# A change to a kernel

A Trainium2 kernel in Tile. Each change is traced through the code before it is run; then its result is given, and at the end why.

## The inputs

From the reference program:

~~~python
D_MODEL = 1024
BATCH = 1
SEQ = 512
DEPTH = 1
N_META = 16
SSM_WIDTH = D_MODEL // 2
SSM_GROUP = 16
SSM_GROUPS = SSM_WIDTH // SSM_GROUP
SSM_STATE = 64
MLSTM_WIDTH = D_MODEL // 2
MLSTM_HEADS = 4
MLSTM_HEAD_DIM = MLSTM_WIDTH // MLSTM_HEADS
MLSTM_CHUNK = 64
QK_CONV = 4
FFN_DIM = 2816
FFN_CONV = 3
NORM_EPS = 1e-6
PAD_LOG_INPUT_GATE = -1e4
IN_WIDTHS = (SSM_WIDTH, MLSTM_WIDTH, MLSTM_WIDTH, MLSTM_WIDTH, MLSTM_WIDTH, MLSTM_HEADS, MLSTM_HEADS, D_MODEL, D_MODEL)
IN_SPLITS = tuple(int(s) for s in np.cumsum(IN_WIDTHS)[:-1])
N_IN = int(sum(IN_WIDTHS))
HEAD_DIM = 64
MEM_LEN = 256
NEG = -1e30
SCALE = HEAD_DIM ** -0.5
A_HEADS = 4
A_CONFIGS = ((128, 1), (512, 4), (2048, 16))
B_HEADS = 4
SB_BLOCK = 128
C_HEADS = 4
C_KV_HEADS = 2
C_WINDOW = 128
D_HEADS = 4
MOBA_BLOCK = 256
MOBA_TOPK = 3
MOBA_QCHUNK = 16
BAND_BLOCK = 128
REL_BUCKETS = 32
REL_MAX_DIST = 2048
A_BIAS_LO = 0
C_BIAS_LO = A_HEADS
D_BIAS_LO = A_HEADS + C_HEADS
X_HEADS = 4
X_HEAD_DIM = 64
def setup_inputs(seed=0):
    out = dict(first_inputs(seed))
    for name, value in second_inputs(seed + 1).items():
        if name != "x":
            out[name + "_2"] = value
    return out
def setup_inputs(seed=0):
    import zlib
    import numpy as np
    out = dict(_drawn_inputs(seed))
    spreads = {}
    factors = {'g_mix_post': 3.23,
     'ssm_lambda_re': 64.0,
     'b_qk_conv': 4.404,
     'g_head_norm': 3.774,
     'g_ffn_pre': 3.265,
     'g_ffn_post': 4.838,
     'b_ffn_conv': 4.753,
     'g_mix_2': 4.73,
     'g_group_2': 5.546,
     'sinks_2': 24.613,
     'g_cross_2': 8.0,
     'g_mem_2': 8.0,
     'g_mlp_2': 4.581,
     'g_final_2': 7.386}
    for name, (base, spread) in spreads.items():
        noise = np.random.default_rng([zlib.crc32(name.encode()), seed]).standard_normal(out[name].shape)
        drawn = base * np.exp(spread * noise) if base else spread * noise
        out[name] = __import__('jax').numpy.asarray(drawn.astype(out[name].dtype))
    for name, factor in factors.items():
        out[name] = (out[name] * factor).astype(out[name].dtype)
    return out
~~~

## The kernel

This version passes the check below. Parts that the changes do not touch are left out, as marked.

~~~python
import math
from contextlib import ExitStack
import numpy as np
import concourse.bass as bass
import concourse.tile as tile
from concourse import mybir
from concourse._compat import with_exitstack
from concourse.masks import make_identity
FT = mybir.dt.float32
FR = mybir.dt.float32r
AF = mybir.ActivationFunctionType
OP = mybir.AluOpType
# ... lines 13 to 15 left out
P = 128
DM = 1024
KT = DM // P
SEQ = 512
NM = 16
L = SEQ + NM
# ... lines 22 to 40 left out
TAIL = [(T0, 258), (T0 + 258, 256)]
HALF = [(NM, 256), (NM + 256, 256)]
WHOLE = [(NM, SEQ)]
# ... lines 44 to 54 left out
class Net:
    def __init__(self, ctx, tc, I, out, dump=None):
        self.ctx, self.tc, self.nc, self.I, self.out = ctx, tc, tc.nc, I, out
# ... lines 58 to 62 left out
        self.wst = ent("wst", 3)
        self.whi = ent("whi", 3)
# ... lines 65 to 73 left out
        self.ones = c.tile([P, P], FT, name="ones")
        nc.vector.memset(self.ones, 1.0)
        self.ones2 = c.tile([P, 2], FR, name="ones2")
        nc.vector.tensor_copy(self.ones2, self.ones[:, 0:2])
# ... lines 78 to 82 left out
        nc.gpsimd.affine_select(self.tri, self.ones, pattern=[[1, P]], compare_op=OP.is_ge, fill=0.0, base=0,
# ... lines 84 to 87 left out
    def split(self, hi, lo, src, gain=None):
        nc = self.nc
        if gain is None:
            nc.scalar.activation(hi, src, AF.Copy)
            nc.vector.tensor_tensor(lo, src, hi.bitcast(FT), OP.subtract)
        else:
            nc.scalar.activation(hi, src, AF.Copy, scale=gain)
            nc.vector.scalar_tensor_tensor(lo, src, gain, hi.bitcast(FT), OP.mult, OP.subtract)
    def weights(self, src, shape, own=None, ready=None):
# ... lines 97 to 100 left out
        if ready is not None:
            hi, lo = ((own or p).tile([P, 1024], FR, name=name) for p, name in ((self.whi, "whi"), (self.wlo, "wlo")))
# ... lines 103 to 105 left out
        st = self.wst.tile([P, 1024], FT, name="wst")
        nc.sync.dma_start(st[:, 0:n] if len(src.shape) == 2 else st[:, 0:n].rearrange("p (k c) -> p k c", k=src.shape[1]),
                          src)
        hi, lo = ((own or self.whi).tile([P, 1024], FR, name="whi"), (own or self.wlo).tile([P, 1024], FR, name="wlo"))
# ... lines 110 to 112 left out
    def split_early(self, pool, key, src):
        nc = self.nc
        d = self.ready[key] = self.dram.tile([2, P, 1024], FT, name=f"ready{len(self.ready)}")
        st = pool.tile([P, 1024], FT, name="pst")
        nc.gpsimd.dma_start(st, src)
        hi, lo = pool.tile([P, 1024], FR, name="phi"), st.bitcast(FR)
        self.split(hi, lo, st)
# ... lines 120 to 131 left out
        for (t0, n) in ranges:
# ... lines 133 to 136 left out
    def product(self, src, ranges, evac, m=P, after=None, own=None):
        nc = self.nc
        st = {}
        def load():
# ... lines 141 to 156 left out
        return load, pieces + ([after] if after else [])
# ... lines 158 to 167 left out
    def chain(self, jobs, last=None):
        loads = [job[0] for job in jobs] + [last]
        res = []
        for i, (_, pieces) in enumerate(jobs):
            nxt = loads[i + 1]
            res.append((lambda p=pieces[0], nxt=nxt: (nxt(), p())) if nxt else pieces[0])
            res += pieces[1:]
        return loads[0], res
# ... lines 176 to 182 left out
    def next_input(self, act=None, extra=None, more=1):
        act = act or self.act
        self.xh = [act.tile([P, L], FR, name=f"xh{k}") for k in range(KT)]
        self.xl = [act.tile([P, L], FR, name=f"xl{k}") for k in range(KT)]
# ... lines 187 to 191 left out
    def split_x(self, k, gname, t0, n):
        x = self.x[k][:, t0:t0 + n]
        self.split(self.xh[k][:, t0:t0 + n], self.xl[k][:, t0:t0 + n], x, self.p(gname, k))
# ... lines 195 to 198 left out
    def add_square(self, accs, x, k):
# ... lines 200 to 202 left out
        if k < len(accs):
            nc.scalar.activation(acc, x, AF.Square)
            return
        for c in range(0, n, 264):
            w = min(264, n - c)
            sq = self.nrm.tile([P, 264], FT, name="sq", bufs=2)[:, 0:w]
            nc.scalar.activation(sq, x[:, c:c + w], AF.Square)
            (nc.vector if k % len(accs) else nc.gpsimd).tensor_tensor(acc[:, c:c + w], acc[:, c:c + w], sq, OP.add)
    def rstd(self, *a, **kw):
        for _ in self.rstd_steps(*a, **kw):
            pass
        return self.r
    def rstd_wide(self, out, accs, t, width=DM, bank=None, late=False):
# ... lines 216 to 219 left out
        for j, acc in enumerate(accs):
            mm = nc.tensor.matmul(ps, self.ones, acc, start=j == 0, stop=j == len(accs) - 1)
# ... lines 222 to 230 left out
    def rstd_steps(self, pool, out, accs, n, width=DM, tag="rsr"):
# ... lines 232 to 237 left out
        for j, acc in enumerate(accs):
            for i in range(g):
                nc.tensor.matmul(ps[0:w, i:i + 1], acc[:, i * w:(i + 1) * w], self.ones[:, 0:1], start=i == j == 0,
# ... lines 241 to 250 left out
        if out is not None:
            yield
# ... lines 253 to 257 left out
    def ssm_setup(self, pool, tmp):
# ... lines 259 to 263 left out
        sg = pool.tile([P, 2], FT, name="sg")
        V.memset(sg[0:64, 0:1], 1.0)
        V.memset(sg[64:128, 0:1], -1.0)
        V.memset(sg[0:64, 1:2], -1.0)
        V.memset(sg[64:128, 1:2], 1.0)
        pos, neg = sg[:, 0:1], sg[:, 1:2]
# ... lines 270 to 291 left out
        yield
# ... lines 293 to 320 left out
        for at in (1, 2, 4):
            n = at
            cmul(pr[:, at + 1:at + 1 + n, :], pi[:, at + 1:at + 1 + n, :], pr[:, 1:1 + n, :], pi[:, 1:1 + n, :],
                 pr[:, at, :], pi[:, at, :], n)
# ... lines 325 to 375 left out
        for tr, ti, e in ((lor, loi, 3), (hir, hii, 6)):
            V.memset(tr[:, 0, :], 1.0)
            V.memset(ti[:, 0, :], 0.0)
            for n, at in ((1, e), (2, e + 1), (4, e + 2)):
                cmul(tr[:, n:2 * n, :], ti[:, n:2 * n, :], tr[:, 0:n, :], ti[:, 0:n, :], er[at], ei[at], n)
# ... lines 381 to 385 left out
    def ssm_tile(self, ft, ud, out):
# ... lines 387 to 391 left out
        for half in range(2):
# ... lines 393 to 400 left out
            yield
        kv = self.kd[g0:g0 + n].rearrange("g h x -> h g x")
        for half in range(2):
# ... lines 404 to 413 left out
            yield
# ... lines 415 to 417 left out
        for half in range(2):
# ... lines 419 to 427 left out
            yield
# ... lines 429 to 432 left out
        mt = self.ssmp.tile([P, n, 128], FT, name="mt")
        for j in range(TC):
            o = 16 + 16 * (TC - 1 - j)
            nc.sync.dma_start(mt[j * HG:(j + 1) * HG], kv[:, :, o:o + 128])
        yield
# ... lines 438 to 440 left out
        for b in range(2):
# ... lines 442 to 455 left out
            yield
# ... lines 457 to 467 left out
            yield
# ... lines 469 to 474 left out
            yield
# ... lines 476 to 479 left out
            yield
            yp = self.ptr.tile([P, 512], FT, name="tr")[:, 0:GB * NC].rearrange("p (g c) -> p g c", g=GB)
            for j in range(GB):
                g = b * GB + j
                nc.tensor.matmul(yp[:, j, :], mt[:, g, :], u[:, g, :], start=j == 0, stop=False)
# ... lines 485 to 487 left out
            yield
# ... lines 489 to 491 left out
        yield
        c0 = math.sqrt(2.0 / math.pi)
        th = self.ssmt.tile([P, TC, NC], FT, name="u")
        nc.scalar.activation(th, yv, AF.Square)
# ... lines 496 to 499 left out
    def gate_rows(self, pool):
        nc = self.nc
        V = nc.vector
        g8 = self.ring.tile([P, L], FT, name="r12")
        rows = []
        for i in range(2):
            t = self.ring.tile([P, L], FT, name=f"r{13 + i}")
# ... lines 507 to 512 left out
    def gate_scans(self, pool, g8, li, zf):
# ... lines 514 to 519 left out
        sp = self.ring.tile([P, L], FT, name="r15")
# ... lines 521 to 541 left out
        a = self.gate_sums
        ac = pool.tile([P, 5, 4], FT, name="acol")
        for i in range(5):
            s0, ns = (0, NM) if i == 0 else (NM + P * (i - 1), P)
            ps = self.ptr.tile([P, 512], FT, name="tr")
            nc.tensor.transpose(ps[0:ns, 0:P], a[:, s0:s0 + ns], self.ident)
            V.tensor_copy(ac[0:ns, i, :], ps[0:ns, 0:P:32])
        self.acol = ac
    def mlstm_inputs(self, h, raws, ins):
        nc = self.nc
        V = nc.vector
        for which, key in ((0, "q"), (1, "k")):
            raw = raws[which]
            ci = 4 * which + h
            acc = self.hp.tile([P, L], FT, name="cacc")
            nc.scalar.activation(acc, raw, AF.Identity, scale=self.p("w_qk", 4 * ci + 3), bias=self.p("b_qk", ci))
            for j in (2, 1, 0):
                d = 3 - j
                V.scalar_tensor_tensor(acc[:, d:L], raw[:, 0:L - d], self.p("w_qk", 4 * ci + j), acc[:, d:L], OP.mult,
                                       OP.add)
            yield
            s = self.hp.tile([P, L], FT, name="csil")
            nc.scalar.activation(s, acc, AF.Tanh, scale=0.5)
            V.scalar_tensor_tensor(s, s, 1.0, acc, OP.add, OP.mult)
            ins[key] = [self.hq.tile([P, L], FR, name=key + x) for x in "hl"]
            self.split(*ins[key], s, 0.5 if which == 0 else 0.5 * 128 ** -0.5)
            yield
        vf = raws[2]
        vh, vl = ins["v"] = [self.hv.tile([P, 5, P], FR, name=n) for n in ("vh", "vl")]
        ps = self.ptr.tile([P, 512], FT, name="tr")
        nc.tensor.transpose(ps[0:NM, 0:P], vf[:, 0:NM], self.ident)
        self.split(vh[0:NM, 0, :], vl[0:NM, 0, :], ps[0:NM, 0:P])
        yield
        ps = self.ptr.tile([P, 512], FT, name="tr")
        for i in range(4):
            nc.tensor.transpose(ps[:, i * P:(i + 1) * P], vf[:, NM + i * P:NM + (i + 1) * P], self.ident)
        self.split(vh[:, 1:5, :].rearrange("p a b -> p (a b)"), vl[:, 1:5, :].rearrange("p a b -> p (a b)"), ps)
        yield
        so = raws[3][:, T0:L]
        nc.scalar.activation(so, so, AF.Tanh, scale=0.5)
        ins["o"] = raws[3]
        ins["m"] = ins["mrow"]
    def decay_row(self, h, ins):
        t = ins["mrow"] = self.hp.tile([P, L], FT, name=f"nmb{h % 2}")
        row = self.nmd[h]
        self.nc.sync.dma_start(t, bass.AP(tensor=row.tensor, offset=row.offset, ap=[[0, P], [1, L]]))
    def mlstm_units(self, h, ins, yb):
        nc = self.nc
        V = nc.vector
        r0 = 32 * h
        row = self.rows[r0:r0 + 1, :]
        st = {}
        def unit(t0, n, bi, blocks):
            (qh, ql), (kh, kl), (vh, vl) = ins["q"], ins["k"], ins["v"]
            i, s0, ns = blocks[bi]
            ts = max(t0, s0)
            w = t0 + n - ts
            off = ts - t0
            last = bi == len(blocks) - 1
            sp = self.pst.tile([P, 512], FT, name="st")
            self.mm3(sp[0:ns, 0:w], [(kh[:, s0:s0 + ns], kl[:, s0:s0 + ns], qh[:, ts:ts + w], ql[:, ts:ts + w])])
            dt = self.hm.tile([P, 258], FT, name="dt")
            V.tensor_scalar(dt[0:ns, 0:w], ins["m"][0:ns, ts:ts + w], self.acol[0:ns, i, h:h + 1], 0.0, OP.add, OP.min)
            nc.scalar.activation(dt[0:ns, 0:w], dt[0:ns, 0:w], AF.Exp)
            if s0 + ns > ts:
                o, m = ts - s0, s0 + ns - ts
                nc.gpsimd.tensor_tensor(dt[0:ns, 0:m], dt[0:ns, 0:m], self.tri[0:ns, o:o + m], OP.mult)
            yield
            V.tensor_tensor(dt[0:ns, 0:w], sp[0:ns, 0:w], dt[0:ns, 0:w], OP.mult)
            sh, sl = (self.hm.tile([P, 258], FR, name=x) for x in ("sh", "sl"))
            self.split(sh[0:ns, 0:w], sl[0:ns, 0:w], dt[0:ns, 0:w])
            yield
            if bi == 0:
                st["num"] = self.pacc.tile([P, 512], FT, name="num")
                st["den"] = self.pacc.tile([P, 512], FT, name="den")
            num, den = st["num"], st["den"]
            self.mm3(num[:, off:n], [(vh[0:ns, i, :], vl[0:ns, i, :], sh[0:ns, 0:w], sl[0:ns, 0:w])],
                     start=bi == 0, stop=last)
            nc.tensor.matmul(den[0:2, off:n], self.ones2[0:ns], sh[0:ns, 0:w], start=bi == 0, stop=False)
            nc.tensor.matmul(den[0:2, off:n], self.ones2[0:ns], sl[0:ns, 0:w], start=False, stop=last)
            if not last:
                return
            sq = self.hm.tile([P, 258], FT, name="sqn")
            nc.scalar.activation(yb[:, t0:t0 + n], num[:, 0:n], AF.Copy, scale=self.p("g_head", h))
            nc.scalar.activation(row[:, t0:t0 + n], den[0:1, 0:n], AF.Square)
            nc.scalar.activation(sq[:, 0:n], num[:, 0:n], AF.Square)
            yield
            V.tensor_tensor(row[:, t0:t0 + n], row[:, t0:t0 + n], self.e2[r0:r0 + 1, t0:t0 + n], OP.max)
            y = yb[:, t0:t0 + n]
            V.scalar_tensor_tensor(y, ins["o"][:, t0:t0 + n], 1.0, y, OP.add, OP.mult)
            ss = self.pst.tile([P, 512], FT, name="st")
            nc.tensor.matmul(ss[0:1, 0:n], self.ones[:, 0:1], sq[:, 0:n], start=True, stop=True)
            V.scalar_tensor_tensor(row[:, t0:t0 + n], row[:, t0:t0 + n], EPS * P, ss[0:1, 0:n], OP.mult, OP.add)
        res = []
        for (t0, n) in TAIL:
            blocks = [(0, 0, NM)] + [(i, NM + P * (i - 1), P) for i in range(1, 5) if NM + P * (i - 1) < t0 + n]
            res += [unit(t0, n, bi, blocks) for bi in range(len(blocks))]
        return res
    def mixer(self):
        nc, tc = self.nc, self.tc
        V = nc.vector
        I = self.I
        with ExitStack() as es:
            mx = self.pool(es, "mx")
            self.ring = self.pool(es, "ring")
            self.yab = self.pool(es, "yab")
            self.negm, self.e2, self.rows = (mx.tile([P, L], FT, name=n) for n in ("negm", "e2", "rows"))
            V.memset(self.rows, 1.0)
            yas = [self.yab.tile([P, L], FT, name=f"ya{f}") for f in range(4)]
            sgs = [self.pool(es, "sgp")] * 4
            sga = [sgs[0].tile([P, LQ], FT, name=f"sga{f}") for f in range(4)]
            raws = {}
            def raw(i, h):
                t = raws[i, h] = self.ring.tile([P, L], FT, name=f"r{4 * h + i}")
                return self.product(I["w_in"][4 + 4 * i + h], FULL, lambda ps, t0, n: V.tensor_tensor(
                    t[:, t0:t0 + n], ps, self.rs[:, t0:t0 + n], OP.mult))
            def gate(f, out):
                def ev(ps, t0, n):
                    o = out()[:, t0 - T0:t0 - T0 + n]
                    V.tensor_tensor(o, ps, self.rs[:, t0:t0 + n], OP.mult)
                    nc.scalar.activation(o, o, AF.Tanh, scale=0.5)
                return self.product(I["w_in"][f], TAIL, ev)
            with ExitStack() as e2:
                self.ptr = self.pool(e2, "ptr", 2, PS)
                self.pmx = self.pool(e2, "pmx", 3, PS)
                ss = self.pool(e2, "ss")
                uds = []
                with tc.tile_pool(name="tmp0", bufs=1, side="right", reuse_waits="tile") as tmp:
                    self.next_input(extra=tmp, more=3)
                    rs = self.rs
                    def inputs(ft):
                        u = tmp.tile([P, TC, NC], FT, name="u", bufs=2)
                        uv = u.rearrange("p j c -> p c j")
                        ud = self.dram.tile([TC, P, NC], FT, name=f"ud{ft}")
                        uds.append(ud)
                        return self.product(
                            I["w_in"][ft], FULL,
                            lambda ps, t0, n: V.tensor_tensor(
                                uv[:, t0 // TC:(t0 + n) // TC, :], ps.rearrange("p (c j) -> p c j", j=TC),
                                rs[:, t0:t0 + n].rearrange("p (c j) -> p c j", j=TC), OP.mult),
                            after=lambda: nc.sync.dma_start(ud.rearrange("j p c -> p j c"), u))
                    jobs = [inputs(ft) for ft in range(4)]
                    jobs[0][0]()
                    load, pieces = self.chain([(lambda: None, jobs[0][1]), (lambda: None, jobs[1][1])] + jobs[2:])
                    setup = self.ssm_setup(ss, tmp)
                    next(setup)
                    self.x = [tmp.tile([P, L], FT, name=f"x{k}") for k in range(KT)]
                    for k in range(KT):
                        if k == 1:
                            jobs[1][0]()
                        nc.sync.dma_start(self.x[k], I["x"][:, k, :])
                    for k in range(KT):
                        self.split(self.xh[k], self.xl[k], self.x[k], self.p("g_mix_pre", k))
                    early = [0, 1, 3, 4, 7, 8, 10, 11, 14, 15]
                    for i in early:
                        pieces[i]()
                    for k in range(KT):
                        self.add_square(self.nacc, self.x[k], k)
                    self.log_exp_tables()
                    for (t0, n) in FULL:
                        known = self.rstd_wide(rs[:, t0:t0 + n], [a[:, t0:t0 + n] for a in self.nacc],
                                               tmp.tile([P, 264], FT, name=f"rw{t0}"),
                                               bank=self.ptr.tile([P, 512], FT, name="tr"), late=True)
                    for i, piece in enumerate(pieces):
                        if i not in early:
                            piece()
                    with tc.issue_after(known.ins):
                        for _ in setup:
                            pass
                self.ssmp = self.pool(e2, "ssmp", 2)
                self.ssmt = self.pool(e2, "ssmt")
                load, fill = self.chain([self.gate_rows(mx)] + [raw(i, h) for h in range(4) for i in range(4)] + [
                    gate(20 + f, lambda f=f: sga[f]) for f in range(4)])
                load()
                fill.insert(25, lambda: self.gate_columns(mx))
                first = 14
                for piece in fill[:first]:
                    piece()
                steps = []
                for ft in range(4):
                    steps += [self.ssm_tile(ft, uds[ft], yas[ft])] + [None] * 8
                self.weave([(steps + [None] * 8, fill[first:])])
                self.pmx = None
            sgp = self.pool(es, "sgp2")
            sgs += [sgp] * 4
            sga += [sgp.tile([P, LQ], FT, name=f"sga{f}") for f in range(4, KT)]
            mt = self.pool(es, "mtmp", 2)
            self.ybp = self.pool(es, "ybp")
            ybs = [self.ybp.tile([P, L], FT, name=f"yb{h}") for h in range(4)]
            gb = {}
            def gate_b(f):
                if f not in gb:
                    gb[f] = self.ring.tile([P, L], FT, name=f"r{f}")[:, 0:LQ]
                return gb[f]
            with ExitStack() as e2:
                self.ptr = self.pool(e2, "ptr", 1, PS)
                self.pst = self.pool(e2, "pst", 2, PS)
                self.pacc = self.pool(e2, "pacc", 1, PS)
                self.third = 3
                self.hp = self.pool(e2, "hp")
                self.hq = self.pool(e2, "hq", 2)
                self.hv = self.pool(e2, "hv", 2)
                self.hm = self.pool(e2, "hm", 2)
                ins = [{} for h in range(4)]
                prep = lambda h: self.mlstm_inputs(h, [raws[i, h] for i in range(4)], ins[h])
                gates = [gate(20 + f, lambda f=f: sga[f]) for f in range(4, KT)] + [
                    gate(28 + f, lambda f=f: gate_b(f)) for f in range(KT)]
                a2, b2 = [], []
                def pairs():
                    new = [self.act.tile([P, L], FR, name=f"{n}{k}") for k in range(KT) for n in ("xh", "xl")]
                    for f in range(4):
                        a2.append((new[2 * f], new[2 * f + 1]))
                        b2.append((new[2 * f + 8], new[2 * f + 9]))
                pre, glu = self.glu_jobs(yas, a2, sgp, mt)
                load, fill = self.chain(gates + glu)
                nglu = sum(len(p) for _, p in glu)
                fill[-nglu:-nglu] = pre + [pairs]
                load()
                for h in range(2):
                    self.decay_row(h, ins[h])
                for _ in prep(0):
                    pass
                units = []
                def prepare(h):
                    if h > 1:
                        self.decay_row(h, ins[h])
                    yield from prep(h)
                for h in range(4):
                    us = self.mlstm_units(h, ins[h], ybs[h])
                    units += ([prepare(h + 1)] if h < 3 else []) + us
                self.weave([(units, fill)])
                row = self.rows[:, T0:L]
                mg = []
                load, branch = self.branches(mg, sga, gb, a2, b2)
                for f in range(3):
                    load(f)
                nc.scalar.activation(row, row, AF.Ln, scale=1.0 / P)
                nc.scalar.activation(row, row, AF.Exp, scale=-0.5)
                for f in range(3):
                    branch(f, 0)
                for h in range(4):
                    for (t0, n) in TAIL:
                        ps = self.pst.tile([P, 512], FT, name="st")[:, 0:n]
                        nc.tensor.matmul(ps, self.ident[:, 32 * h:32 * h + 1].to_broadcast([P, P]),
                                         self.rows[:, t0:t0 + n], start=True, stop=True)
                        y = ybs[h][:, t0:t0 + n]
                        V.tensor_tensor(y, y, ps, OP.mult)
                        self.split(b2[h][0][:, t0:t0 + n], b2[h][1][:, t0:t0 + n], y, 0.5)
            if self.dump:
                for h in range(4):
                    self.dump("ya", h, yas[h])
                    self.dump("yb", h, ybs[h])
            self.third = 0
            self.pmx = self.pool(es, "pmx2", 3, PS)
            for f, i in [(0, 1)] + [fi for f in range(1, KT) for fi in ((f, 1), (f + 2, 0)) if fi[0] < KT]:
                branch(f, i)
            jobs = self.merge(self.pool(es, "memp"), mt, yas, ybs, mg, sgs)
        self.ffn(*jobs)
    def pool(self, es, name, bufs=1, space=None, side=None):
        kw = {"reuse_waits": "tile"}
        if space is not None:
            kw["space"] = space
        if side is not None:
            kw["side"] = side
        return es.enter_context(self.tc.tile_pool(name=name, bufs=bufs, **kw))
    def glu_jobs(self, yas, a2, sgp, mt):
        nc = self.nc
        st = {}
        names = [f"r{i}" for i in range(8, 15)]
        def first(f):
            pair = [self.ring.tile([P, L], FR, name=names.pop(0)) if names else
                    sgp.tile([P, L], FR, name="a1") for _ in range(2)]
            st[f] = pair
            self.split(pair[0][:, T0:L], pair[1][:, T0:L], yas[f][:, T0:L], 0.5)
        def load(i):
            st["w", i] = self.weights(self.I["w_glu"][i], (4, 256))
        def part(f, t0, n):
            ps = self.product_bank()
            self.mm3(ps[:, 0:n], self.terms(st["w", f // 2], (f % 2) * P, [st[i] for i in range(4)], t0, n, 4))
            sg = mt.tile([P, 258], FT, name="sg")[:, 0:n]
            nc.scalar.activation(sg, ps[:, 0:n], AF.Tanh, scale=0.5)
            nc.vector.scalar_tensor_tensor(sg, sg, 1.0, yas[f][:, t0:t0 + n], OP.add, OP.mult)
            self.split(a2[f][0][:, t0:t0 + n], a2[f][1][:, t0:t0 + n], sg, 0.25)
        pre = [lambda f=f: first(f) for f in range(4)]
        return pre, [(lambda i=i: load(i), [lambda f=f, r=r: part(f, *r) for f in (2 * i, 2 * i + 1) for r in TAIL])
                     for i in range(2)]
    def branches(self, mg, sga, gb, a2, b2):
        nc = self.nc
        V = nc.vector
        I = self.I
        free = [8, 9, 10, 11, 12, 13, 14, 15, 0, 1, 2, 3, 4, 5, 6, 7]
        ws = {}
        def branch(f, i):
            if f not in ws:
                load(f)
            wh, wl = ws[f]
            if i:
                mg.append([self.ring.tile([P, L], FR, name=f"r{j}") for j in free[2 * f:2 * f + 2]])
            for (t0, n) in TAIL:
                gs = (sga[f][:, t0 - T0:t0 - T0 + n], gb[f][:, t0 - T0:t0 - T0 + n])
                ps = self.product_bank()
                self.mm3(ps[:, 0:n], self.terms((wh[:, 4 * i:4 * i + 4], wl[:, 4 * i:4 * i + 4]), 0, (a2, b2)[i],
                                                t0, n, 4))
                V.scalar_tensor_tensor(gs[i], gs[i], 1.0, ps[:, 0:n], OP.add, OP.mult)
                if i:
                    nc.gpsimd.tensor_tensor(gs[0], gs[0], gs[1], OP.add)
                    self.split(mg[f][0][:, t0:t0 + n], mg[f][1][:, t0:t0 + n], gs[0], 0.5)
        def load(f):
            ws[f] = self.weights(I["w_ab"][f], (8, P))
        return load, branch
    def merge(self, mem, mt, yas, ybs, mg, sgs):
        nc = self.nc
        V = nc.vector
        I = self.I
        self.xp = self.pool(self.ctx, "xp", side="right")
        self.load_x(self.xp, I["x"], [nc.sync])
        self.bias_rows(mt)
        self.log_exp_tables()
        self.next_input()
        yo = [sgs[f].tile([P, LQ], FT, name=f"sga{f}") for f in range(KT)]
        memory = self.memory_input(mem)
        steps = memory
        for i, (t0, n) in enumerate(TAIL):
            acc = mt.tile([P, 258], FT, name="acc")[:, 0:n]
            for f in range(KT):
                w = self.weights(I["w_out"][f], (8, P))
                ps = self.product_bank()
                self.mm3(ps[:, 0:n], self.terms(w, 0, mg, t0, n, KT))
                accs = self.out_tile(mt, ps[:, 0:n], yo[f][:, t0 - T0:t0 - T0 + n], acc, f, "g_mix_post", KT - 1)
                for _ in range(2 if i == 0 or f > 4 else 1):
                    next(steps, None)
            for _ in steps:
                pass
            steps = self.post_norm(mt, [y[:, t0 - T0:t0 - T0 + n] for y in yo], accs, t0, n, "g_ffn_pre",
                                   self.product_bank)
        e2 = ExitStack()
        jobs = self.ffn_jobs(e2)
        load, early = self.chain(self.memory_keys(mem), jobs[0][0])
        early.insert(0, load)
        jobs[0] = (lambda: None, jobs[0][1])
        rest = []
        for load, pieces in jobs[0:3]:
            early += [load] + pieces[0:3]
            rest += pieces[3:]
        load, pieces = self.chain(jobs[3:])
        rest = [load] + rest + pieces
        for h in range(12):
            rest.insert(12 * h + 12, lambda h=h: self.bias_lines(h))
        self.zip_steps(steps, early)
        self.pmx = None
        return e2, rest
    def zip_steps(self, steps, fill):
        n, done = 12, 0
        for i in range(n):
            if next(steps, self) is self:
                break
            upto = len(fill) * (i + 1) // n
            for job in fill[done:upto]:
                job()
            done = upto
        for _ in steps:
            pass
        for job in fill[done:]:
            job()
        return ()
    def terms(self, w, c0, ys, t0, n, kt, k0=0, m=P):
        wh, wl = w
        return [(wh[:, k, c0:c0 + m], wl[:, k, c0:c0 + m], ys[k0 + k][0][:, t0:t0 + n], ys[k0 + k][1][:, t0:t0 + n])
                for k in range(kt)]
    def out_tile(self, pool, ps, y, acc, f, gname, apart=None):
        nc = self.nc
        nc.scalar.activation(y, ps, AF.Copy, scale=self.p(gname, f))
        if f == 0:
            nc.scalar.activation(acc, ps, AF.Square)
        else:
            sq = pool.tile([P, 258], FT, name="osq")[:, 0:ps.shape[-1]]
            nc.scalar.activation(sq, ps, AF.Square)
            if f == apart:
                return [acc, sq]
            nc.gpsimd.tensor_tensor(acc, acc, sq, OP.add)
    def post_norm(self, pool, ys, accs, t0, n, gnext, bank=None):
# ... lines 923 to 925 left out
        yield
        for k in range(KT):
# ... lines 928 to 931 left out
            yield
        yield from self.rstd_steps(self.nrm, self.rs[:, t0:t0 + n], [a[:, t0:t0 + n] for a in self.nacc], n,
                                   tag=f"rc{t0}")
        self.rcol[t0] = self.r
    def ffn_jobs(self, e2):
        nc = self.nc
        V = nc.vector
        I = self.I
# ... lines 940 to 942 left out
        for f in range(NFF):
# ... lines 944 to 961 left out
            def end(t=t, f=f):
                hi, lo = (self.fp.tile([P, SEQ], FR, name=f"h{x}{f}") for x in "hl")
                V.tensor_tensor(t["u"], t["u"], t["c"], OP.mult)
                self.split(hi, lo, t["u"])
                self.hid.append((hi, lo))
            jobs.append(self.product(I["w_gate"][f], TAIL, gate, after=conv))
            jobs.append(self.product(I["w_up"][f], HALF if f < 2 else WHOLE, up, after=end))
        return jobs
    def ffn(self, e2, rest):
        nc = self.nc
        I = self.I
        with ExitStack() as es:
            self.fp = self.pool(es, "fp")
            self.hid = hid = []
            with ExitStack() as e3:
                self.pmx = self.pool(e3, "pmx3", 3, PS)
                pool = self.pool(e3, "pre")
# ... lines 979 to 1006 left out
    def bias_rows(self, mt):
# ... lines 1008 to 1010 left out
        rel = mt.tile([32, 12], FT, name="rel", bufs=1)
# ... lines 1012 to 1022 left out
    def bias_lines(self, h):
        row = self.gd[h]
        self.nc.sync.dma_start(self.ed[h], bass.AP(tensor=row.tensor, offset=row.offset, ap=[[0, P], [1, 640]]))
# ... lines 1026 to 1028 left out
    def stack_q(self, qn, n=SEQ):
        nc = self.nc
        out = []
        for j in range(2):
            r, o = slice(64 * j, 64 * j + 64), slice(64 - 64 * j, 128 - 64 * j)
            qs = self.qk.tile([P, n], FR, name="qs")
# ... lines 1035 to 1038 left out
    def stack_k(self, kn):
        nc = self.nc
        out = []
        for j in range(2):
            r, o = slice(64 * j, 64 * j + 64), slice(64 - 64 * j, 128 - 64 * j)
            kh, kl = (self.qk.tile([P, SEQ], FR, name=t) for t in ("kh", "kl"))
# ... lines 1045 to 1050 left out
    def softmax_units(self, q, ks, v, vc, y, yr, window, bias=None, sink=None, keys=SEQ, tag=lambda pair: pair,
# ... lines 1052 to 1056 left out
        st = {}
        def unit(ti):
            pair, i = divmod(ti, 2)
            wins = [window(2 * pair + n) for n in range(2)]
# ... lines 1061 to 1067 left out
            qs, q0 = q(pair)
# ... lines 1069 to 1071 left out
            p = self.at.tile([P, keys], FT, name="e")[:, 0:w]
            nm, den = (self.at.tile([P, 1], FT, name=n) for n in ("nm", "den"))
# ... lines 1074 to 1077 left out
            else:
                V.tensor_reduce(nm, ps[:, 0:w], AX.X, OP.max, negate=True)
                nc.scalar.activation(p, ps[:, 0:w], AF.Exp, bias=nm, accum_out=den)
            yield
            if bias is not None:
                nc.scalar.activation(p, p, AF.Exp, scale=-1.0, bias=nm, accum_out=den)
            if sink is not None:
                e = self.at.tile([P, 1], FT, name="es")
                nc.scalar.activation(e, sink[0], AF.Exp, bias=nm)
                V.tensor_tensor(den, den, e, OP.add)
            V.reciprocal(den, den)
            V.tensor_scalar(p, p, den, None, OP.mult)
            yield
# ... lines 1091 to 1093 left out
            yield
            if i == 0:
                n = wins[1][1] - f0
                k = tag(pair)
                full = 1280 if k and keys == SEQ else 512
                st["p"] = [self.ap.tile([P, full], FR, name=f"{t}{k}")[:, 0:256 * n].rearrange(
# ... lines 1100 to 1102 left out
            at = (slice(None), slice(k0 - f0, k1 - f0), slice(i * P, (i + 1) * P))
            self.split(pth[at], ptl[at], src)
            if i == 0:
                return
            yield
            yp = self.ptr.tile([P, 512], FT, name="tr")
            (a0, a1), (b0, b1) = wins
            both = [j for j in range(nkt) if a0 <= j < a1 and b0 <= j < b1]
            jobs = [(j, 0, 256) for j in both]
            jobs += [(j, 0, P) for j in range(a0, a1) if j not in both]
# ... lines 1113 to 1117 left out
            nc.scalar.activation(y[yr, pair * 256:pair * 256 + 256], yp[0:64, 0:256], AF.Copy)
        return [unit(i) for i in range(4)]
    def stick_units(self, q, ks, v, vc, y, yr):
# ... lines 1121 to 1123 left out
        st = {}
        def unit(i):
            if i == 3:
                st["s"] = [self.ap.tile([P, 1280], FR, name=t) for t in ("pth1", "ptl1")]
# ... lines 1128 to 1134 left out
            e = self.at.tile([P, 512], FT, name="e")[:, 0:w]
# ... lines 1136 to 1138 left out
            yield
            V.scalar_tensor_tensor(e, z[:, 0:w], 0.0, e, OP.max, OP.add)
            G.tensor_tensor(e[:, 0:P], e[:, 0:P], self.strict, OP.mult)
            self.split(*st[i], e)
            yield
# ... lines 1144 to 1149 left out
            a = self.at.tile([P, 512], FT, name="e")[:, 0:w]
# ... lines 1151 to 1155 left out
            yield
            ah, al = (self.ap.tile([P, SEQ], FR, name=n)[:, 0:w] for n in ("pth0", "ptl0"))
            V.tensor_copy(ah, a)
            V.tensor_tensor(al, a, ah.bitcast(FT), OP.subtract)
            yield
# ... lines 1161 to 1169 left out
    def weave(self, sets):
# ... lines 1171 to 1176 left out
        for gens, fill in sets:
            gens = list(gens() if callable(gens) else gens)
            done = 0
            for n, g in enumerate(gens):
# ... lines 1181 to 1185 left out
                upto = len(fill) * (n + 1) // len(gens)
                for job in fill[done:upto]:
# ... lines 1188 to 1192 left out
    def hybrid(self):
        nc = self.nc
        V = nc.vector
        I = self.I
        with ExitStack() as es:
# ... lines 1198 to 1211 left out
            nc.gpsimd.affine_select(self.strict, self.ones, pattern=[[1, P]], compare_op=OP.is_gt, fill=0.0, base=0,
                                    channel_multiplier=-1)
            lower = c.tile([P, P], FT, name="lower")
            nc.gpsimd.affine_select(lower, self.ones, pattern=[[-1, P]], compare_op=OP.is_ge, fill=0.0, base=0,
                                    channel_multiplier=1)
            self.ntri = c.tile([P, P], FR, name="ntri")
            V.tensor_scalar(self.ntri, lower, -1.0, None, OP.mult)
            self.nones = c.tile([P, P], FR, name="nones")
            V.tensor_scalar(self.nones, self.ones, -1.0, None, OP.mult)
# ... lines 1221 to 1224 left out
            def pair(f, scale, then, ranges=WHOLE, own=None):
                st = {}
                def load():
# ... lines 1228 to 1247 left out
                return load, jobs + [lambda: then(st["t"])]
            def queries(name, j, ranges=WHOLE, own=None):
                return pair({"A": 0, "B": 6, "C": 12, "D": 16}[name] + j, 0.125,
                            lambda t: boxes[name].update({("q", j): self.stack_q(t)}), ranges, own)
            def keys(name, j, ranges=WHOLE, own=None):
                if name == "C":
                    return pair(14, 1.0, lambda t: boxes["C"].update({("k", 0): self.stack_k(t)}))
                return pair({"A": 2, "B": 8, "D": 18}[name] + j, 1.0,
                            lambda t: boxes[name].update({("k", j): self.stack_k(t)}), ranges, own)
            def new_v(name):
                pool = self.vx if name == "D" else self.vp
                boxes[name]["v"] = tuple(pool.tile([P, 4, 256], FR, name=n) for n in ("v2h", "v2l"))
                return boxes[name]["v"]
            def values(name):
                if name == "C":
                    def then(vf):
# ... lines 1264 to 1267 left out
                        self.split(vh[:, :, 0:P], vl[:, :, 0:P], pt.rearrange("p (a b) -> p a b", a=4))
                    return pair(15, 1.0, then)
                ws = []
                def load():
# ... lines 1272 to 1274 left out
                def tile_(t):
# ... lines 1276 to 1281 left out
                    self.split(vh[:, t, :], vl[:, t, :], ps[:, 0:256], col[:, t % 2:t % 2 + 1])
                return load, [lambda t=t: tile_(t) for t in range(4)]
            def finish(g):
# ... lines 1285 to 1289 left out
                for k in (2 * g, 2 * g + 1):
                    V.scalar_tensor_tensor(ys[k], ys[k], self.p("g_group_2", k), r, OP.mult, OP.mult)
                    out[k] = pieces(k)
                    self.split(*out[k], ys[k])
            pieces = lambda k: [self.act.tile([P, L], FR, name=f"{n}{k}")[:, 0:SEQ] for n in ("xh", "xl")]
            def finish_band(t0, n):
                s = slice(t0 - NM, t0 - NM + n)
                sq = [self.at.tile([P, SEQ], FT, name="e")[:, 0:n] for k in (4, 5)]
                for k in (4, 5):
                    nc.scalar.activation(sq[k - 4], ys[k][:, s], AF.Square)
                    if out[k] is None:
                        out[k] = pieces(k)
                r = self.at.tile([P, SEQ], FT, name="e")[:, 0:n]
                self.rstd_wide(r, sq, self.at.tile([P, SEQ], FT, name="e"), 256)
                for k in (4, 5):
                    y = ys[k][:, s]
                    V.scalar_tensor_tensor(y, y, self.p("g_group_2", k), r, OP.mult, OP.mult)
                    self.split(out[k][0][:, s], out[k][1][:, s], y)
            causal = lambda i: (0, i + 1)
            band = lambda i: (max(0, i - 1), i + 1)
            def heads(name, j):
                def gens():
                    box = boxes[name]
                    g = "ABCD".index(name)
                    if name == "C":
                        yield from band_heads(j)
                        return
                    for i in range(2):
                        h = 2 * j + i
                        y, yr, q = ys[2 * g + j], slice(64 * i, 64 * i + 64), box["q", j][i]
                        if name == "B":
                            yield from self.stick_units(q, box["k", j][i], box["v"], 64 * h, y, yr)
                            continue
                        e = self.bias_tile({"A": 0, "D": 8}[name] + h)
                        yield from self.softmax_units(lambda pair, q=q: (q, 256 * pair), box["k", j][i], box["v"],
                                                      64 * h, y, yr, causal, e)
                return gens
            def band_heads(pair):
                box = boxes["C"]
                if pair == 0:
                    for j in range(2):
                        ys[4 + j] = bt.tile([P, SEQ], FT, name="qkn")
                    for h in range(4):
                        j, i = divmod(h, 2)
                        q = box["q", j][i]
                        box["u", h] = self.softmax_units(
                            lambda pair, q=q: (q, 256 * pair), box["k", 0][j], box["v"], 64 * j, ys[4 + j],
                            slice(64 * i, 64 * i + 64), band, self.bias_tile(4 + h),
                            (self.par[:, sk + h:sk + h + 1], nsink[:, h:h + 1]),
                            tag=lambda pair, h=h: 1 if pair else h % 2, again=True)
                for h in range(4):
                    yield from box["u", h][2 * pair:2 * pair + 2]
            def project_out(f):
                st = {}
                def load():
# ... lines 1345 to 1351 left out
                return load, [make]
# ... lines 1353 to 1364 left out
            flat = [job for _, jobs in plan for job in jobs]
# ... lines 1366 to 1380 left out
            fill = expand(plan[0][1])
            early = [0, 1] + [7 * i + n for i in range(3) for n in (4, 5, 6)]
            self.zip_steps(self.steps, [fill[i] for i in early])
            self.tail.close()
            for i, job in enumerate(fill):
# ... lines 1386 to 1388 left out
            self.at = self.pool(e2, "at", 6)
# ... lines 1390 to 1398 left out
    def memory_input(self, mp):
# ... lines 1400 to 1404 left out
        for k in range(KT):
            mem = mp.tile([P, MEM], FT, name="mem", bufs=2)
            nc.sync.dma_start(mem, self.I["mem"][:, k, :])
            if k % 2 == 0:
                pair = [p.tile([P, L], FR, name=f"{n}{k // 2}") for n, p in (("ya", self.yab), ("yb", self.ybp))]
            for m, t in zip((mh, ml), pair):
                m.append(t[:, MEM * (k % 2):MEM * (k % 2) + MEM])
            self.split(mh[k], ml[k], mem, self.p("g_mem_2", k))
            self.add_square(macc, mem, k)
            yield
        yield from self.rstd_steps(mp, rm, macc, MEM)
        self.mcol = self.r
    def memory_keys(self, mp):
        I = self.I
# ... lines 1419 to 1422 left out
        def keys(f):
            st = {}
            def load():
                st["w"] = self.weights(I["w_xk"][f], (8, P))
            def make():
# ... lines 1428 to 1431 left out
                ks = [mp.tile([P, MEM], FR, name=t) for t in ("kh", "kl")]
                self.split(*ks, kn)
# ... lines 1434 to 1436 left out
            return load, [make]
        v = [mp.tile([P, 2, 256], FR, name=n) for n in ("vh", "vl")]
        ws = []
        def load():
            ws.extend(self.weights(I["w_xv"][c], (4, 256)) for c in range(2))
        def values(t):
# ... lines 1443 to 1446 left out
            self.split(v[0][:, t, :], v[1][:, t, :], ps[:, 0:256], self.mcol[:, t:t + 1])
# ... lines 1448 to 1450 left out
        return [keys(0), keys(1), (load, [lambda t=t: values(t) for t in range(2)])]
    def memory_load(self, pool):
        k = pool.tile([P, 8, MEM], FR, name="xk")
        v = pool.tile([P, 4, 256], FR, name="xv")
# ... lines 1455 to 1458 left out
    def cross(self, es, out):
        nc = self.nc
        V = nc.vector
        I = self.I
# ... lines 1463 to 1469 left out
        self.at = self.pool(es, "at3", 4)
# ... lines 1471 to 1476 left out
        def rest(i):
            def load():
# ... lines 1479 to 1489 left out
            return load, [[lambda f=f, h=h: make(f, *h) for f in (2 * i, 2 * i + 1)] for h in HALF]
# ... lines 1491 to 1499 left out
        def split_o(t0, n):
            s = slice(t0 - NM, t0 - NM + n)
            os_[t0] = [[cp.tile([P, 256], FR, name=f"o{x}{f}") for x in "hl"] for f in range(2)]
            for f in range(2):
                self.split(*os_[t0][f], o[f][:, s])
# ... lines 1505 to 1535 left out
        for h in range(4):
            q = lambda pair, h=h: (qs[HALF[pair][0], h // 2][h % 2], 0)
            units.append(self.softmax_units(q, kss[h], v, 64 * h, o[h // 2], slice(64 * (h % 2), 64 * (h % 2) + 64),
                                            lambda i: (0, 2), keys=MEM, tag=lambda pair, h=h: h % 2))
        by_pair = [[units[h][2 * pair + i] for h in range(4) for i in range(2)] for pair in range(2)]
# ... lines 1541 to 1549 left out
        fill = iter(mups[1][1][0:3])
        for f in range(KT):
            outputs(f, *B)
            next(fill, lambda: None)()
        self.factors(*B)
        for _, pieces in mups:
            for piece in pieces[3:6]:
                piece()
    def mlp_up(self, f, pool, tmp, ranges, own=None):
        nc = self.nc
        pair = []
        def ev(ps, t0, n):
            s = slice(t0 - NM, t0 - NM + n)
            if not pair:
                pair.extend(pool.tile([P, SEQ], FR, name=f"h{x}{f % 16}") for x in "hl")
                self.hid.append(pair)
# ... lines 1566 to 1568 left out
            self.split(pair[0][:, s], pair[1][:, s], r)
        return self.product(self.I["w_mup"][f], ranges, ev, own=own)
    def mlp(self):
        nc = self.nc
        V = nc.vector
        I = self.I
        with ExitStack() as es:
# ... lines 1576 to 1578 left out
            mt = self.pool(es, "mlpt", 2)
            rs = self.rs[:, NM:L]
            r2 = mp.tile([P, SEQ], FT, name="r2")
# ... lines 1582 to 1585 left out
            def finish(s, squares, n):
                r = fp.tile([P, n], FT, name="r", bufs=2)
                self.rstd_wide(r, squares, fp.tile([P, 256], FT, name="rw"))
                yield
# ... lines 1590 to 1593 left out
            for grp in range(2):
                if grp:
                    self.hid = []
                ups = [self.mlp_up(grp * 16 + f, self.me if f < 2 else mp, mt, WHOLE)
                       for f in range(len(self.hid), 16)]
                load, pieces = self.chain(ups)
                load()
# ... lines 1601 to 1603 left out
                for f in range(KT):
# ... lines 1605 to 1607 left out
                    for (t0, n) in HALF if last else WHOLE:
# ... lines 1609 to 1618 left out
                        t = mt.tile([P, SEQ], FT, name="dn")[:, 0:n]
# ... lines 1620 to 1623 left out
                        if last:
                            nc.scalar.activation(t, x, AF.Square)
# ... lines 1626 to 1629 left out
            for g in finals:
                for _ in g:
                    pass
@with_exitstack
def block_kernel(ctx, tc, I, out, dump=None):
# ... lines 1635 to 1671 left out
    by = np.arange(SEQ).reshape(4, 8, HG).transpose(0, 2, 1).reshape(-1)
# ... lines 1673 to 1742 left out
~~~

## The check

Each version is built for the chip and then run in the instruction-level simulator with its race detector on. The run must end, and the outputs must be finite and agree with the reference within bounds. A version can fail by a data race, a semaphore race, a deadlock, NaN or inf, wrong values, a read of memory that it has not written, or a refusal by the build. The simulator fills memory that was never written with NaN and refuses most reads of bytes that still belong to an earlier tile. Tile gives a tile its slot at its first write; tiles of one tag take their slots in the order in which the code first writes them, while other ready work may be reordered; a deadlock over slots is found when the kernel is built.

## Change 1, to the kernel above

~~~diff
--- before.py
+++ after.py
@@ -752,10 +752,12 @@
                     for f in range(4):
                         a2.append((new[2 * f], new[2 * f + 1]))
                         b2.append((new[2 * f + 8], new[2 * f + 9]))
-                pre, glu = self.glu_jobs(yas, a2, sgp, mt)
-                load, fill = self.chain(gates + glu)
-                nglu = sum(len(p) for _, p in glu)
-                fill[-nglu:-nglu] = pre + [pairs]
+                pre, glu, post = self.glu_jobs(yas, a2, mt)
+                ahead = 10
+                load, fill = self.chain(gates[0:ahead] + glu + gates[ahead:])
+                at = sum(len(p) for _, p in gates[0:ahead])
+                fill[at:at] = pre
+                fill += [pairs] + post
                 load()
                 for h in range(2):
                     self.decay_row(h, ins[h])
@@ -804,13 +806,11 @@
         if side is not None:
             kw["side"] = side
         return es.enter_context(self.tc.tile_pool(name=name, bufs=bufs, **kw))
-    def glu_jobs(self, yas, a2, sgp, mt):
+    def glu_jobs(self, yas, a2, mt):
         nc = self.nc
         st = {}
-        names = [f"r{i}" for i in range(8, 15)]
         def first(f):
-            pair = [self.ring.tile([P, L], FR, name=names.pop(0)) if names else
-                    sgp.tile([P, L], FR, name="a1") for _ in range(2)]
+            pair = [self.ring.tile([P, L], FR, name=f"r{i}") for i in (2 * f, 2 * f + 1)]
             st[f] = pair
             self.split(pair[0][:, T0:L], pair[1][:, T0:L], yas[f][:, T0:L], 0.5)
         def load(i):
@@ -820,11 +820,13 @@
             self.mm3(ps[:, 0:n], self.terms(st["w", f // 2], (f % 2) * P, [st[i] for i in range(4)], t0, n, 4))
             sg = mt.tile([P, 258], FT, name="sg")[:, 0:n]
             nc.scalar.activation(sg, ps[:, 0:n], AF.Tanh, scale=0.5)
-            nc.vector.scalar_tensor_tensor(sg, sg, 1.0, yas[f][:, t0:t0 + n], OP.add, OP.mult)
-            self.split(a2[f][0][:, t0:t0 + n], a2[f][1][:, t0:t0 + n], sg, 0.25)
+            y = yas[f][:, t0:t0 + n]
+            nc.vector.scalar_tensor_tensor(y, sg, 1.0, y, OP.add, OP.mult)
+        def halves(f, t0, n):
+            self.split(a2[f][0][:, t0:t0 + n], a2[f][1][:, t0:t0 + n], yas[f][:, t0:t0 + n], 0.25)
         pre = [lambda f=f: first(f) for f in range(4)]
         return pre, [(lambda i=i: load(i), [lambda f=f, r=r: part(f, *r) for f in (2 * i, 2 * i + 1) for r in TAIL])
-                     for i in range(2)]
+                     for i in range(2)], [lambda f=f, r=r: halves(f, *r) for r in TAIL for f in range(4)]
     def branches(self, mg, sga, gb, a2, b2):
         nc = self.nc
         V = nc.vector
~~~

### Trace

**Step 1. The hunks in order.**
- `mixer`: `glu_jobs` now returns three lists and loses `sgp`. The job chain becomes `gates[0:10] + glu + gates[10:]`. `pre` goes in at index `at`, and `pairs` and `post` go at the end of `fill`.
- `glu_jobs` head: `names` (r8 to r14) and the `a1` tile in `sgp` are gone. `first(f)` takes ring tags `r{2f}` and `r{2f+1}`.
- `part`: the product goes back into `yas[f]` in place of `sg`, and the split into `a2` leaves.
- `halves`: a new function that does that split from `yas[f]`. The return gains a list of 8 such lambdas.

**Step 2. Do the lists fit together?** `chain` emits every piece of each job in order and folds the next job's load into the first piece of the current one. With `ahead = 10`, `at` is the number of pieces in the first ten gate jobs, so `fill[at]` is the first piece of `glu[0]`. Inserting the four `pre` lambdas there puts them after all pieces of those ten gates and before the first `part`. `glu[0]`'s weights load runs inside the first piece of `gates[9]`, and `st["w", 0]` is set before `part` reads it. `load(1)` runs in `glu[0]`'s first piece, likewise in time. The return expression is a 3-tuple and the caller unpacks three. This closes.

**Step 3. Is `a2` filled before it is indexed?** `halves` indexes `a2[f]` when called. `fill += [pairs] + post` runs `pairs` first, and `pairs` appends four entries to `a2` and four to `b2`. `part` no longer touches `a2`. `branches` is called after the weave, so both lists are full by then. This closes on the `fill +=` line.

**Step 4. Does writing `yas[f]` in place destroy an operand?** `part(0, ...)` overwrites `yas[0]` while `part(1..3)` still need the full GLU input. Their matmuls take `[st[i] for i in range(4)]`, the split copies, and `first(f)` made all four copies before any `part`. The elementwise factor of `part(f, t0, n)` is only `yas[f][:, t0:t0 + n]`. TAIL is (T0, 258) and (T0+258, 256), so its ranges are disjoint and each is scaled once. `halves` applies 0.25 to (tanh+1)·y, as the old split did. The operands are fp32 SBUF tiles on VectorE with output and second input identical, so there is no shifted overlap. The values are right if the schedule exists.

**Step 5. Which ring tiles are live where `first` runs?** `raw(i, h)` writes tag `r{4h+i}`: head 0 holds r0 to r3 and head 1 holds r4 to r7. `gates` is four jobs `gate(20 + f, ...)` for f = 4 to 7, which write `sga`, followed by eight jobs `gate(28 + f, lambda f=f: gate_b(f))` for f = 0 to 7. So `gates[0:10]` is the four `sga` jobs plus the b-gates f = 0 to 5.

Each b-gate's evacuation calls `out()`, which is `gate_b(f)`, and that executes `self.ring.tile([P, L], FT, name=f"r{f}")`. When index `at` is reached, the second tiles of tags r0 to r5 have therefore been made and written by `V.tensor_tensor(o, ps, ...)` and the Tanh.

**Step 6. First trip of `pre`.** `first(0)` runs `self.ring.tile(... name=f"r{i}") for i in (0, 1)`: the third tile of r0 and the third of r1. `first(1)` takes r2 and r3. `first(2)` takes r4 and r5. `first(3)` takes r6 and r7, whose b-gates (f = 6, 7) have not been traced yet.

The ring is `self.pool(es, "ring")`, so `bufs=1` and each tag has one slot. The third r0 tile can be given its slot at its first write, in `self.split(pair[0]...)`, only when `gb[0]` is released.

**Step 7. When is `gb[0]` released?** Could it be dead before `first(0)`? Its reader is in `branch`: `gs = (sga[f]..., gb[f]...)`. For i = 0 only `gs[0]` is used. For i = 1, `V.scalar_tensor_tensor(gs[1], gs[1], 1.0, ps...)` and the GpSimd add read `gb[f]`. So the last accesses to `gb[0]` are in `branch(0, 1)`, called as the first entry of the list after the `e2` block. A release depends on all accessors of the tile, so `gb[0]` keeps r0 until `branch(0, 1)` has run.

**Step 8. Can `branch(0, 1)` run before `first(0)` writes?** Following `branch(0, 1)` backwards:
- Before its GpSimd add, `gs[0]` is `sga[0]`, and `branch(0, 0)` rewrites that through `V.scalar_tensor_tensor(gs[0], gs[0], 1.0, ps...)`. `branch(0, 1)` reads that result.
- `branch(0, 0)` multiplies with `self.terms(..., (a2, b2)[0], ...)`, so it reads `a2[0]` to `a2[3]`.
- `a2` is written by `halves`, which reads the `yas[f]` that `part` wrote.
- `part` multiplies with `st[0]` to `st[3]`, and `st[0]` is the pair in r0 and r1 that `first(0)` writes.

The cycle is: `first(0)` needs slot r0; slot r0 needs the release of `gb[0]`; that needs `branch(0, 1)`; that needs `branch(0, 0)`; that needs `a2`; that needs `part`; and that needs `first(0)`. Every link is a true data dependency or the single slot. Letting other ready work go ahead breaks no link, and the first-write order within tag r0 is fixed with `gb[0]` ahead of the pair.

**Step 9. Middle and last trips.** r2 and r3 meet the same cycle through `gb[2]` and `gb[3]`, and r4 and r5 through `gb[4]` and `gb[5]`. For r6 and r7 the order is raw, then pair, then `gb[6]`/`gb[7]`. The pair's last reader is `part`, traced before `gates[10:]`, so these two tags alone would clear. Six of the eight tags are locked.

**Step 10. Could this show up as overwritten data instead?** Only if the slot were handed over while `gb[0]` still had accessors. The check states that a slot is given at first write and that slot deadlocks are found when the kernel is built, so the pair's write waits instead of landing on the gate's bytes. Tile tracks the release, leaving no unordered pair of accesses to race.

**Step 11. Remaining places.** The old code took r8 to r14 and `a1`, which no b-gate uses, so that cycle did not exist there. Dropping `a1` only shrinks `sgp`. The `product_bank` body is left out, and nothing found here rests on it.

**Step 12. Weighing.** The one fault found is the slot cycle on r0 to r5, with `ahead = 10` placing six b-gates before the GLU pairs of the same single-slot tags. It holds on every schedule, and it is met at build, ahead of any value comparison. The forecast is a deadlock over slots.

Verdict before the run: it deadlocks (chance of passing: 3 in 100).

### Result

The version deadlocked.

~~~text
DeadlockException: Deadlock detected!
Tile ya0_5068 (needed by I-5071, InstDMACopy from kernel.py::1019) is waiting for a slot of tag 'ya0' (without tag= or offset=, a tile's tag is its name) of pool 'yab' (bufs=1); all of that tag's slots are held by ya0_106.
Tile ya1_5077 (needed by I-5080, InstDMACopy from kernel.py::1019) is waiting for a slot of tag 'ya1' (without tag= or offset=, a tile's tag is its name) of pool 'yab' (bufs=1); all of that tag's slots are held by ya1_107.
Tile ya2_5069 (needed by I-5072, InstDMACopy from kernel.py::1020) is waiting for a slot of tag 'ya2' (without tag= or offset=, a tile's tag is its name) of pool 'yab' (bufs=1); all of that tag's slots are held by ya2_108.
Tile ya3_5078 (needed by I-5081, InstDMACopy from kernel.py::1020) is waiting for a slot of tag 'ya3' (without tag= or offset=, a tile's tag is its name) of pool 'yab' (bufs=1); all of that tag's slots are held by ya3_109.
Tile r0_3850 (needed by I-3852, InstActivation from kernel.py::94) is waiting for a slot of tag 'r0' (without tag= or offset=, a tile's tag is its name) of pool 'ring' (bufs=1); all of that tag's slots are held by r0_3239.
Tile r2_3882 (needed by I-3884, InstActivation from kernel.py::94) is waiting for a slot of tag 'r2' (without tag= or offset=, a tile's tag is its name) of pool 'ring' (bufs=1); all of that tag's slots are held by r2_3462.
Tile r4_3886 (needed by I-3888, InstActivation from kernel.py::94) is waiting for a slot of tag 'r4' (without tag= or offset=, a tile's tag is its name) of pool 'ring' (bufs=1); all of that tag's slots are held by r4_3686.
Tile whi_4115 (needed by I-4117, InstActivation from kernel.py::110) is waiting for a slot of tag 'whi' (without tag= or offset=, a tile's tag is its name) of pool 'whi' (bufs=3); all of that tag's slots are held by whi_3741, whi_3921, whi_4009.
[cut]
~~~

## Trying a fix

Steps 5 to 8 found this: `r0_3850`, `r2_3882` and `r4_3886` are the pairs' tiles; `r0_3239`, `r2_3462` and `r4_3686` are gates. The ya and `whi` waits likely follow; the message is cut. Pairs need tags that those six gates do not hold; the patch also avoids `r11` and `r15`.

~~~diff
--- before.py
+++ after.py
@@ -811,5 +811,5 @@
         st = {}
         def first(f):
-            pair = [self.ring.tile([P, L], FR, name=f"r{i}") for i in (2 * f, 2 * f + 1)]
+            pair = [self.ring.tile([P, L], FR, name=f"r{i}") for i in (6, 7, 8, 9, 10, 12, 13, 14)[2 * f:2 * f + 2]]
             st[f] = pair
             self.split(pair[0][:, T0:L], pair[1][:, T0:L], yas[f][:, T0:L], 0.5)
~~~

The eight pairs' tags now avoid r0 to r5, and r11 and r15 with the output gates of heads 2 and 3. Gates 6 and 7 follow the last part, so r6 and r7 clear. No tag or space is added, and the early GLU and in-place product stay. The risk is the left-out `weave`: if `prepare(3)` lags, r12 to r14 free late, but its transposes use `ptr`, not the products' banks, so waiting should close no cycle. Chance of passing: 87 in 100.

The patched version passed the check.

The pass confirms that with the pairs on r6 to r10 and r12 to r14 the slot cycle is gone; the version was not run on a chip. The patch cures the fault and keeps the early GLU, the in-place product and the dropped `a1`. It gives up the change's r0 to r5 for the pairs. There are four pairs on eight tags: the first pair, on r6 and r7, waits for raws of head 1, and the other three now wait for raws of heads 2 and 3. Whether r11 and r15 had to be avoided at the earlier place is untested; the kernel before the change passed with a pair's tile on r11, with the pairs later in `fill`. That the products do not use `ptr` rests on the left-out `product_bank`.

## Why change 1 failed

The rule that decides the case: one slot per tag (the code's `bufs=1`), which a later tile gets only when the earlier tile's last use is done. Before the change the pairs took r8 to r14 and `a1`. No b-gate writes those tags, so no pair waited for a gate that needed its result.

On a chip. The build stops while the instructions are being ordered, so no program exists and nothing reaches a chip.

The trace in hindsight. Steps 5 to 8 decided it: the gates' tags, the single slot, the last reader `branch(0, 1)` and the closed chain back to `first(0)`.

Step 9 holds for r2 and r3, where the links run through `branch(2, 1)` and `branch(3, 1)`. Its order for r6 and r7, raw, then pair, then gate, is kept in the patched version, and the pass agrees that it clears.

The odd tags r1, r3 and r5 are not named in the printed part of the message. Their first write is the `lo` write of `split`, which reads the `hi` that is never written, so the cut part need not name them either.

Steps 5 and 8 take it from the call sites that `product` calls its evacuation and that `mm3` reads its operands, since those lines are left out; the results agree with both.

To carry over. When a change moves work or gives its tiles tags that other tiles use, list which tiles of those tags are first written before it and still hold the slots (here one per tag), find each one's last use, and check that this use does not need the moved work's result.
